# A change to a kernel

A Trainium2 kernel in Tile. Each change is traced through the code before it is run; then its result is given, and at the end why.

## The inputs

From the reference program:

~~~python
D_MODEL = 1024
BATCH = 1
SEQ = 1024
DEPTH = 1
DEC_BATCH = 1
DEC_SEQ = 64
PAST_LEN = 512
CHUNK = 64
Q_BLOCK = 128
EPS = 1e-6
MLA_HEADS = 4
Q_LORA = 384
KV_LORA = 256
QK_NOPE = 128
QK_ROPE = 64
QK_DIM = QK_NOPE + QK_ROPE
V_DIM = 128
ROPE_THETA = 10000.0
MLA_WIDTH = MLA_HEADS * V_DIM
GLA_HEADS = 4
GLA_DK = 64
GLA_DV = 128
GLA_GATE_RANK = 16
GLA_TAU = 16.0
GLA_WIDTH = GLA_HEADS * GLA_DV
MIX_WIDTH = MLA_WIDTH + GLA_WIDTH
IN_SPLITS = (Q_LORA, KV_LORA, QK_ROPE, GLA_HEADS * GLA_DK, GLA_HEADS * GLA_DK, GLA_WIDTH, GLA_GATE_RANK, GLA_WIDTH)
IN_COLS = Q_LORA + KV_LORA + QK_ROPE + 2 * GLA_HEADS * GLA_DK + GLA_WIDTH + GLA_GATE_RANK + GLA_WIDTH
D_FF = 4 * D_MODEL
kernel_name = 'hymba_mla_gla_adaln_stream_step'
_drawn_inputs = setup_inputs
def setup_inputs(seed: int = 0) -> dict:
    key = jax.random.key(seed)
    ks = jax.random.split(key, 28)
    def nrm(k, shape, s):
        return jax.random.normal(k, shape, jnp.float32) * s
    def gain(k, shape):
        return 1.0 + 0.02 * jax.random.normal(k, shape, jnp.float32)
    return {
        'x_prompt': nrm(ks[0], (BATCH, SEQ, D_MODEL), 1.0),
        'x_sample': nrm(ks[1], (DEC_BATCH, DEC_SEQ, D_MODEL), 1.0),
        'cache_mla_latent': nrm(ks[2], (DEPTH, DEC_BATCH, PAST_LEN, KV_LORA), 1.0),
        'cache_mla_krope': nrm(ks[3], (DEPTH, DEC_BATCH, PAST_LEN, QK_ROPE), 1.0),
        'state_gla': nrm(ks[4], (DEPTH, DEC_BATCH, GLA_HEADS, GLA_DK, GLA_DV), 1.0),
        'c_prompt': nrm(ks[5], (BATCH, D_MODEL), 1.0),
        'c_sample': nrm(ks[6], (DEC_BATCH, D_MODEL), 1.0),
        'w_ada': nrm(ks[7], (DEPTH, D_MODEL, 6 * D_MODEL), D_MODEL ** -0.5),
        'b_ada': nrm(ks[8], (DEPTH, 6 * D_MODEL), 0.02),
        'g_norm1': gain(ks[9], (DEPTH, D_MODEL)),
        'w_in': nrm(ks[10], (DEPTH, D_MODEL, IN_COLS), D_MODEL ** -0.5),
        'g_q_lora': gain(ks[11], (DEPTH, Q_LORA)),
        'w_uq': nrm(ks[12], (DEPTH, Q_LORA, MLA_HEADS * QK_DIM), Q_LORA ** -0.5),
        'g_kv_lora': gain(ks[13], (DEPTH, KV_LORA)),
        'w_ukv': nrm(ks[14], (DEPTH, KV_LORA, MLA_HEADS * (QK_NOPE + V_DIM)), KV_LORA ** -0.5),
        'g_q_head': gain(ks[15], (DEPTH, QK_DIM)),
        'g_k_head': gain(ks[16], (DEPTH, QK_DIM)),
        'w_gate_up': nrm(ks[17], (DEPTH, GLA_GATE_RANK, GLA_HEADS * GLA_DK), GLA_GATE_RANK ** -0.5),
        'b_gate_up': nrm(ks[18], (DEPTH, GLA_HEADS * GLA_DK), 0.1),
        'g_gla_out': gain(ks[19], (DEPTH, GLA_WIDTH)),
        'w_out': nrm(ks[20], (DEPTH, MIX_WIDTH, D_MODEL), MIX_WIDTH ** -0.5),
        'g_norm2': gain(ks[21], (DEPTH, D_MODEL)),
        'w_up': nrm(ks[22], (DEPTH, D_MODEL, D_FF), D_MODEL ** -0.5),
        'w_down': nrm(ks[23], (DEPTH, D_FF, D_MODEL), D_FF ** -0.5),
    }
def setup_inputs(seed=0):
    import zlib
    import numpy as np
    out = dict(_drawn_inputs(seed))
    spreads = {}
    factors = {'cache_mla_krope': 4.311,
     'g_norm1': 3.115,
     'g_q_lora': 24.199,
     'g_kv_lora': 7.148,
     'g_q_head': 25.071,
     'g_k_head': 23.158,
     'g_gla_out': 22.333,
     'g_norm2': 10.261}
    for name, (base, spread) in spreads.items():
        noise = np.random.default_rng([zlib.crc32(name.encode()), seed]).standard_normal(out[name].shape)
        drawn = base * np.exp(spread * noise) if base else spread * noise
        out[name] = __import__('jax').numpy.asarray(drawn.astype(out[name].dtype))
    for name, factor in factors.items():
        out[name] = (out[name] * factor).astype(out[name].dtype)
    return out
~~~

## The kernel

This version passes the check below. Parts that the changes do not touch are left out, as marked.

~~~python
from contextlib import ExitStack
import numpy as np
import concourse.bass as bass
import concourse.tile as tile
from concourse import mybir
from concourse.masks import make_identity
from concourse._compat import with_exitstack
F32 = mybir.dt.float32
F32R = mybir.dt.float32r
I32 = mybir.dt.int32
AF = mybir.ActivationFunctionType
ALU = mybir.AluOpType
# ... lines 13 to 15 left out
P = 128
D = 1024
KT = D // P
SEQ = 1024
DEC = 64
PAST = 512
TOK = SEQ + DEC
H = 4
# ... lines 24 to 57 left out
def layer(ctx: ExitStack, tc: tile.TileContext, I, O):
# ... lines 59 to 75 left out
    def heads(ap):
        return ap.rearrange("p (h t) -> p h t", h=H)
# ... lines 78 to 109 left out
    r_d = dram.tile([P, H, TOK], F32, name="r_d")
# ... lines 111 to 461 left out
    with gctx:
# ... lines 463 to 486 left out
        QL = [big.tile([P, 2, 2 * P], F32, name=f"QL{j}") for j in range(2)]
# ... lines 488 to 576 left out
        def gla():
            tails = []
            rot = 0
            def begin(u):
# ... lines 581 to 595 left out
                def factors(d, hf):
                    nonlocal rot
                    ql = QL[rot % 2]
# ... lines 599 to 603 left out
                    for j in range(2):
                        rs = slice(64 * j, 64 * j + 64)
                        DVE.tensor_tensor(out=ql[rs, j, 0:w].rearrange("p (x h) -> p x h", h=hf), in0=dv[rs, :, 1],
                                          in1=qv[rs], op=ALU.mult)
                    return d, ql
# ... lines 609 to 644 left out
            def out(i, n, a, qe, ST, sb_old):
# ... lines 646 to 657 left out
                for hd in range(H):
# ... lines 659 to 661 left out
                DVE.tensor_tensor(out=heads(og)[:n], in0=heads(o)[:n],
                                  in1=s4[:n, 4:8].rearrange("p (h t) -> p h t", t=1).broadcast_to([n, H, P]), op=ALU.mult)
                tails.append((TILES[i][0], n, og))
            def tail():
                off, n, og = tails.pop(0)
                tp = tp_bank()
                for hd in range(H):
                    PE.transpose(tp[:, P * hd:P * hd + n], og[:n, P * hd:P * hd + P], ident[:n, :n])
                mo = gw.tile([P, H, P], F32, name="mog", bufs=1)
                for hd in range(H):
# ... lines 672 to 676 left out
            for u, tl in enumerate(UNITS):
# ... lines 678 to 685 left out
                ST = gw.tile([P, 2, H, P], F32, name="ST")
# ... lines 687 to 693 left out
                for a in range(nt):
                    for hd in range(H):
# ... lines 696 to 704 left out
                for lv, hf in enumerate(halves):
                    (d, ql), nb = ready.pop(0), n // (2 * hf)
# ... lines 707 to 717 left out
                    qv = ql[:, :, 0:w].rearrange("p j (c a t) -> p j c a t", c=2, a=nt)
# ... lines 719 to 771 left out
    class KV:
        def __init__(self, pool, w):
            tg = "" if w == 512 else "s"
            self.kh = pool.tile([P, H, w], F32R, name="kh" + tg)
            self.kl = pool.tile([P, H, w], F32R, name="kl" + tg)
            self.kr = pool.tile([P, H, w], F32R, name="kr" + tg)
            self.v = pool.tile([P, (w + P - 1) // P, H, P], F32, name="v" + tg)
# ... lines 779 to 782 left out
    def split_T(pool, raw, nb, n, tag):
        ch = pool.tile([P, nb, P], F32R, name=tag + "h", bufs=2 if nb == 2 else 1)
        cl = pool.tile([P, nb, P], F32R, name=tag + "l", bufs=2 if nb == 2 else 1)
        ACT.copy(ch[:, :, :n], raw[:, :, :n])
        DVE.tensor_tensor(out=cl[:, :, :n], in0=raw[:, :, :n], in1=f32(ch[:, :, :n]), op=ALU.subtract)
        return ch, cl
    def keys_values(lh, ll, ki, tab, n, kv, slot):
        ukh, ukl = groups["UK"]
        kn = kw.tile([P, H, P], F32, name="kn")
        ss = kw.tile([P, 9], F32, name="ssk")
        R = kw.tile([P, 1, 2, 64], F32, name="R")
        a = kw.tile([P, 1, 64], F32, name="ra")
        t_ = kw.tile([P, 1, 64], F32, name="rt")
        ACT.activation(t_[:n, 0], kraw[:n, ki], AF.Square, accum_out=ss[:n, 8:9])
        DVE.tensor_tensor(out=a[:n, 0], in0=kraw[:n, ki], in1=tabk[:n, tab, 0], op=ALU.mult)
        DVE.tensor_tensor(out=t_[:n, 0], in0=kraw[:n, ki], in1=tabk[:n, tab, 1], op=ALU.mult)
        DVE.tensor_tensor(out=R[:n, 0, :, 0:32], in0=a[:n, :, 0:32].broadcast_to([n, 2, 32]),
                          in1=t_[:n, :, 32:64].broadcast_to([n, 2, 32]), op=ALU.subtract)
        DVE.tensor_tensor(out=R[:n, 0, :, 32:64], in0=a[:n, :, 32:64].broadcast_to([n, 2, 32]),
                          in1=t_[:n, :, 0:32].broadcast_to([n, 2, 32]), op=ALU.add)
        kr = kw.tile([P, H, P], F32, name="krt", bufs=1)
        for g in range(2):
            pk = g_bank()
            for kt in range(2):
                mm3(pk[:n], lh[:, kt, :n], ll[:, kt, :n], ukh[:, kt, 512 * g:512 * g + 512],
                    ukl[:, kt, 512 * g:512 * g + 512], kt == 0, kt == 1)
            pg = pk[:n].rearrange("p (h c) -> p h c", h=2)
            DVE.tensor_copy(kn[:n, 2 * g:2 * g + 2], pg[:, :, 0:P])
            for j in range(2):
                ACT.activation(kr[:n, 2 * g + j], pg[:, j, 0:P], AF.Square, accum_out=ss[:n, 2 * g + j:2 * g + j + 1])
            DVE.tensor_copy(kv.v[:n, slot, 2 * g:2 * g + 2], pg[:, :, P:2 * P])
            yield 1300, 0, None
        POOL.tensor_scalar(out=ss[:n, 4:8], in0=ss[:n, 0:4], scalar1=ss[:n, 8:9], scalar2=192 * EPS, op0=ALU.add, op1=ALU.add)
        POOL.tensor_tensor(out=ss[:n, 4:8], in0=ss[:n, 4:8], in1=mhalf[:n], op=ALU.pow)
        rs = ss[:n, 4:8].rearrange("p (h o) -> p h o", o=1).broadcast_to([n, H, P])
        DVE.tensor_tensor(out=kn[:n], in0=kn[:n], in1=rs, op=ALU.mult)
        DVE.tensor_tensor(out=kr[:n], in0=R[:n].rearrange("p t d c -> p t (d c)").broadcast_to([n, H, P]),
                           in1=rs, op=ALU.mult)
        cs = slice(P * slot, P * slot + n)
        yield 0, 4500, None
        tp = heads(tp_bank())
        for hd in range(H):
            PE.transpose(tp[:, hd, :n], kn[:n, hd], ident[:n, :n])
        ACT.activation(kv.kh[:, :, cs], tp[:, :, :n], AF.Copy, scale=gkhT)
        DVE.scalar_tensor_tensor(out=kv.kl[:, :, cs], in0=tp[:, :, :n], scalar=gkhT, in1=f32(kv.kh[:, :, cs]),
                                 op0=ALU.mult, op1=ALU.subtract)
        yield 450, 800, None
        tp = heads(tp_bank())
        for hd in range(H):
            PE.transpose(tp[:, hd, :n], kr[:n, hd], ident[:n, :n])
        ACT.copy(kv.kr[:, :, cs], tp[:, :, :n])
        DVE.tensor_tensor(out=kv.kr[64:P, :, cs], in0=tp[64:P, :, :n], in1=f32(kv.kr[64:P, :, cs]), op=ALU.subtract)
        yield 450, 600, None
    qts = {}
    def queries(i, ch, cl_, n, tab):
        uqh, uql = groups["UQ"]
        qn = qw.tile([P, H, 192], F32, name="qn")
        ss = aw.tile([P, 8], F32, name="ssq", bufs=4)
        sq = qw.tile([P, 192], F32, name="qsq", bufs=1)
        for g in range(2):
            pq = g_bank()
            for kt in range(3):
                mm3(pq[:n, 0:384], ch[:, kt, :n], cl_[:, kt, :n], uqh[:, kt, 384 * g:384 * g + 384],
                    uql[:, kt, 384 * g:384 * g + 384], kt == 0, kt == 2)
            pg = pq[:n, 0:384].rearrange("p (h c) -> p h c", h=2)
            DVE.tensor_copy(qn[:n, 2 * g:2 * g + 2], pg)
            for j in range(2):
                ACT.activation(sq[:n], pg[:, j], AF.Square, accum_out=ss[:n, 2 * g + j:2 * g + j + 1])
            yield 1500, 0, None
        qr = qw.tile([P, H, 2, 64], F32, name="qr", bufs=1)
        a = qw.tile([P, H, 64], F32, name="qa", bufs=1)
        t_ = qw.tile([P, H, 64], F32, name="qt", bufs=1)
        cs = tabq[:n, tab:tab + 1, 0].broadcast_to([n, H, 64])
        sn = tabq[:n, tab:tab + 1, 1].broadcast_to([n, H, 64])
        DVE.tensor_tensor(out=a[:n], in0=qn[:n, :, P:192], in1=cs, op=ALU.mult)
        DVE.tensor_tensor(out=t_[:n], in0=qn[:n, :, P:192], in1=sn, op=ALU.mult)
        def half(t, o):
            return t[:n, :, o:o + 32].rearrange("p h (o c) -> p h o c", o=1).broadcast_to([n, H, 2, 32])
        DVE.tensor_tensor(out=qr[:n, :, :, 0:32], in0=half(a, 0), in1=half(t_, 32), op=ALU.subtract)
        DVE.tensor_tensor(out=qr[:n, :, :, 32:64], in0=half(a, 32), in1=half(t_, 0), op=ALU.add)
        POOL.tensor_scalar(out=ss[:n, 4:8], in0=ss[:n, 0:4], scalar1=192.0 / 192 ** 2, scalar2=epsq[:n, i:i + 1],
                           op0=ALU.mult, op1=ALU.add)
        POOL.tensor_tensor(out=ss[:n, 4:8], in0=ss[:n, 4:8], in1=mhalf[:n], op=ALU.pow)
        qh = aw.tile([P, H, P], F32R, name="qh")
        ql = aw.tile([P, H, P], F32R, name="ql")
        qrh = aw.tile([P, H, P], F32R, name="qrh")
        qrl = aw.tile([P, H, P], F32R, name="qrl")
        yield 0, 4000, None
        tp = heads(tp_bank())
        for hd in range(H):
            PE.transpose(tp[:, hd, :n], qn[:n, hd, 0:P], ident[:n, :n])
        ACT.activation(qh[:, :, :n], tp[:, :, :n], AF.Copy, scale=gqhT)
        DVE.scalar_tensor_tensor(out=ql[:, :, :n], in0=tp[:, :, :n], scalar=gqhT, in1=f32(qh[:, :, :n]),
                                 op0=ALU.mult, op1=ALU.subtract)
        yield 0, 800, None
        tp = heads(tp_bank())
        for hd in range(H):
            PE.transpose(tp[:, hd, :n], qr[:n, hd].rearrange("p d c -> p (d c)"), ident[:n, :n])
        ACT.copy(qrh[:, :, :n], tp[:, :, :n])
        DVE.tensor_tensor(out=qrl[:, :, :n], in0=tp[:, :, :n], in1=f32(qrh[:, :, :n]), op=ALU.subtract)
        qts[i] = (qh, ql, qrh, qrl, ss)
        yield 0, 800, None
    mos = {}
    def attend(i, hd, n, off, kvs, nkeys, masked):
        qh, ql, qrh, qrl, rq = qts[i]
        st = aw.tile([P, 8], F32, name="sta", bufs=4)
        banks = []
        nch = (nkeys + 511) // 512
        for c in range(nch):
            w = min(512, nkeys - 512 * c)
            kv = kvs[c]
            sp = mm_bank()
            banks.append((sp, w))
            for j, (x, y) in enumerate(((qh, kv.kh), (qh, kv.kl), (ql, kv.kh), (qrh, kv.kr), (qrl, kv.kr))):
                PE.matmul(sp[:n, :w], lhsT=x[:, hd, :n], rhs=y[:, hd, :w], start=(j == 0), stop=(j == 4))
            if masked and c == nch - 1:
                DVE.memset(sp[0:64, w - 64:w], NEG)
            DVE.reduce_max(st[:n, c:c + 1], sp[:n, :w], axis=AX.X)
            yield max(540, w * 2.1), 0, None
        if nch == 2:
            DVE.tensor_tensor(out=st[:n, 0:1], in0=st[:n, 0:1], in1=st[:n, 1:2], op=ALU.max)
        DVE.scalar_tensor_tensor(out=st[:n, 2:3], in0=st[:n, 0:1], scalar=-1.0, in1=rq[:n, 4 + hd:5 + hd],
                                 op0=ALU.mult, op1=ALU.mult)
        pr = [aw.tile([P, 512], F32, name="prob", bufs=4) for c in range(nch)]
        for c, (sp, w) in enumerate(banks):
            ACT.activation(pr[c][:n, :w], sp[:n, :w], AF.Exp, bias=st[:n, 2:3], scale=rq[:n, 4 + hd:5 + hd],
                           accum_out=st[:n, 4 + c:5 + c])
        if nch == 2:
            DVE.tensor_tensor(out=st[:n, 4:5], in0=st[:n, 4:5], in1=st[:n, 5:6], op=ALU.add)
        DVE.reciprocal(st[:n, 6:7], st[:n, 4:5])
        yield 0, 2000 + nkeys * 2.8, None
        state["banks"] -= nch
        op = g_bank()
        nkt = (nkeys + P - 1) // P
        prev = None
        def pv(args):
            pt, k0, kn_ = args
            for k in range(kn_):
                kt = k0 + k
                kw = min(P, nkeys - P * kt)
                PE.matmul(op[:n, 0:P], lhsT=pt[:kw, k, :n], rhs=kvs[kt // 4].v[:kw, kt % 4, hd],
                          start=(kt == 0), stop=(kt == nkt - 1))
        for k0 in range(0, nkt, 4):
            kn_ = min(4, nkt - k0)
            tp = heads(tp_bank())
            pt = aw.tile([P, 4, P], F32, name="pt", bufs=3)
            full = 0
            for k in range(kn_):
                kw = min(P, nkeys - P * (k0 + k))
                PE.transpose(tp[:kw, k, :n], pr[k0 // 4][:n, P * k:P * k + kw], ident[:n, :n])
                full += kw == P
            if full:
                (ACT.copy if k0 == 0 else DVE.tensor_copy)(pt[:, :full, :n], tp[:, :full, :n])
            if full < kn_:
                DVE.tensor_copy(pt[:kw, full, :n], tp[:kw, full, :n])
            yield 110 * kn_, 600, None
            if prev is not None:
                pv(prev)
                yield 880, 1000, None
            prev = (pt, k0, kn_)
        yield 0, 700, None
        pv(prev)
        if i not in mos:
            mos[i] = aw.tile([P, H, P], F32, name="mo")
        ACT.activation(mos[i][:n, hd], op[:n, 0:P], AF.Copy, scale=st[:n, 6:7])
        yield 220 * prev[2], 0, None
    units = []
    state = {"done": {}, "banks": 0}
    kvS, kvN, kvs = [], [], []
    ORDER = [8] + list(range(8))
    def attended(i):
        return lambda: state["done"].get(i, 0) == H
    def past_keys():
        kvS.append(KV(kvA, 512))
        kvN.append(KV(kvA, 64))
        for t in (1, 2):
            load_past(t, kw.tile([P, 256], F32, name="latr"))
        for t in range(4):
            lt = past[t]
            yield 600, 0, has("UK")
            tp = tp_bank()
            for b in range(2):
                PE.transpose(tp[:, b * P:(b + 1) * P], lt[:, b * P:(b + 1) * P], ident)
            lh = kw.tile([P, 2, P], F32R, name="lath")
            ll = kw.tile([P, 2, P], F32R, name="latl")
            if t == 0:
                load_past(3, dp.tile([P, 256], F32, name="past", bufs=1))
            v = tp[:, 0:256].rearrange("p (b t) -> p b t", b=2)
            ACT.copy(lh, v)
            DVE.tensor_tensor(out=ll, in0=v, in1=f32(lh), op=ALU.subtract)
            yield 220, 1000, None
            yield from keys_values(lh, ll, 8 + t, t, P, kvS[0], t)
        yield from new_keys(8)
    def new_keys(i):
        off, n = TILES[i]
        yield 0, 0, has(f"lat {i}")
        lraw = get_T(kw, lat_d, 2, off, n, "latr")
        yield 0, 1875, None
        lh, ll = split_T(kw, lraw, 2, n, "lat")
        yield 0, 1500, None
        if i == 8:
            yield from keys_values(lh, ll, 12, 4, n, kvN[0], 0)
        else:
            yield from keys_values(lh, ll, i, i, n, kvs[i // 4], i % 4)
        done.add(f"k {i}")
    def keys_stream():
        for i in range(8):
            if i == 0:
                kvs.append(KV(kvB, 512))
            if i == 4:
                yield 0, 2000, attended(8)
                kvs.append(KV(kvA, 512))
            yield from new_keys(i)
    def queries_stream():
        for w, i in enumerate(ORDER):
            off, n = TILES[i]
            yield 0, 0, has("UQ")
            craw = get_T(qw, cq_d, 3, off, n, "cqr")
            yield 300, 2500, None
            ch, cl_ = split_T(qw, craw, 3, n, "cq")
            yield 2000, 1500, attended(ORDER[w - 2]) if w >= 1.2 else None
            yield from queries(i, ch, cl_, n, 4 if i == 8 else i)
            for hd in range(H):
                units.append((i, hd))
        qctx.close()
        done.add("proj end")
    def worker():
        while True:
            yield 0, 0, lambda: units or "proj end" in done
            if not units:
                return
            i, hd = units.pop(0)
            off, n = TILES[i]
            nch = 2 if i >= 4 else 1
            yield 0, 0, lambda: f"k {i}" in done and state["banks"] + nch <= 4
            state["banks"] += nch
            if i == 8:
                yield from attend(i, hd, n, off, [kvS[0], kvN[0]], PAST + DEC, False)
            else:
                yield from attend(i, hd, n, off, kvs, off + P, True)
            state["done"][i] = state["done"].get(i, 0) + 1
            if state["done"][i] == H:
                yield 0, 700, None
                tp = heads(tp_bank())
                for hd in range(H):
                    PE.transpose(tp[:, hd, :n], mos[i][:n, hd], ident[:n, :n])
                mt = aw.tile([P, H, P], F32, name="mt", bufs=1)
                ACT.copy(mt[:, :, :n], tp[:, :, :n])
                ACT.dma_start(mix_d[:, 0:4, off:off + n], mt[:, :, :n])
                yield 450, 0, None
    wo = []
    def wo_place(m, k):
        n = min((8 * m + k) // 20, 2)
        return n, 8 * m + k - 20 * n
    def wo_loader(blocks, new, wait=4000):
        raws = {}
        def load(m):
            raws[m] = rawp.tile([P, KT, P], F32, name="raw")
            SP.dma_start(raws[m], I["w_out"][:, m * P:(m + 1) * P].rearrange("(k p) n -> p k n", p=P))
        for m in blocks[:3]:
            load(m)
        yield 0, wait, None
        for u, m in enumerate(blocks):
            k = 0
            while k < KT:
                n, o = wo_place(m, k)
                if n == len(wo):
                    wo.append(new())
                kn = min(KT, k + 20 - o) if n < 2 else KT
                tc.keep_in_program_order(ACT.copy(wo[n][0][:, o:o + kn - k], raws[m][:, k:kn]))
                sub(wo[n][1][:, o:o + kn - k], raws[m][:, k:kn], f32(wo[n][0][:, o:o + kn - k]), DVE)
                k = kn
            if u + 3 < len(blocks):
                load(blocks[u + 3])
            done.add(f"wo {m}")
            yield 1000, 1500, None
    def wo_early():
        yield 0, 0, has("proj end", "mods")
        yield from wo_loader(range(5), lambda: [wp.tile([P, 20, P], F32R, name=n) for n in ("wh", "wl")])
    HW = HT // 2
    mixh, early = [], []
    def mix_pair():
        return [mixh[0].tile([P, 8, HW], F32R, name=f"m{x}0") for x in "hl"]
    def gate(t, r):
        ACT.activation(r, r, AF.Silu)
        DVE.tensor_tensor(out=t, in0=t, in1=r, op=ALU.mult)
    def out_early():
        yield 1000, 0, has("wo 4")
        mixh.append(wctx.enter_context(tc.tile_pool(reuse_waits="tile", name="mixh", bufs=1, side="right")))
        mh, ml = mix_pair()
        mixh.append((mh, ml))
        def fetch(src, k, kn):
            t = rawp.tile([P, kn, HW], F32, name="raw")
            SP.dma_start(t, src[:, k:k + kn, 0:HW])
            return t
        def halves(k, kn, t):
            split(mh[:, k:k + kn], ml[:, k:k + kn], t, DVE)
        t0, t1, r1 = fetch(mix_d, 0, 3), fetch(mix_d, 4, 2), fetch(r_d, 0, 2)
        yield 0, 3000, None
        halves(0, 3, t0)
        gate(t1, r1)
        halves(4, 2, t1)
        t2, r2, t3 = fetch(mix_d, 6, 2), fetch(r_d, 2, 2), fetch(mix_d, 3, 1)
        yield 0, 3000, None
        gate(t2, r2)
        halves(6, 2, t2)
        halves(3, 1, t3)
        yield 0, 2500, lambda: not units
        for m in range(4):
            yield 0, 0, lambda: state["banks"] < 4
            state["banks"] += 1
            po = mm_bank()[:, 0:HW]
            for kt in range(KT):
                n, o = wo_place(m, kt)
                mm3(po, wo[n][0][:, o], wo[n][1][:, o], mh[:, kt], ml[:, kt], kt == 0, kt == KT - 1)
                yield 340, 600, None
            early.append(po)
    def mods():
        for m in (2, 4, 3, 5):
            yield 500, 0, lambda: state["banks"] < 4 and has("UQ")()
            state["banks"] += 1
            yield from mod_vec(m, rawp, "raw", aw, mm_bank, 3)
            state["banks"] -= 1
        done.add("mods")
    def query_latents():
        for g in range(3):
            yield from load_group(f"Q{g}", w_in_cols(P * g, P * g + P), 8, P, step=4, pool=qp,
                                  after=None if g < 2 else has("end Q0"))
    def query_main():
        pend = None
        def sums(g, c, cn, sq):
            pm = g_bank()
            for j in range((cn + P - 1) // P):
                n = min(P, cn - P * j)
                PE.matmul(pm[:n, j:j + 1], lhsT=sq[:, P * j:P * j + n], rhs=ones[:, 0:1], start=True, stop=True)
            for j0, j1, n in ((0, 3, P),) if c < 2 else ((0, 2, P), (2, 3, DEC)):
                dst = mscq[:n, 3 * c + j0:3 * c + j1]
                if g == 0:
                    DVE.tensor_copy(dst, pm[:n, j0:j1])
                else:
                    DVE.tensor_tensor(out=dst, in0=pm[:n, j0:j1], in1=dst, op=ALU.add)
        for g in range(3):
            yield 2000, 0, has(f"Q{g}")
            for c in (2, 0, 1):
                c0, cn = CHUNKS[c]
                ps = yield from columns(f"Q{g}", 0, c0, cn)
                if pend is not None:
                    sums(*pend)
                sq = qp.tile([P, 384], F32, name="sq", bufs=1)
                ACT.activation(sq[:, :cn], ps, AF.Square)
                cq = qp.tile([P, 384], F32, name="cq", bufs=1)
                DVE.tensor_scalar(out=cq[:, :cn], in0=ps, scalar1=gqlT[:, g:g + 1], scalar2=None, op0=ALU.mult)
                SP.dma_start(cq_d[:, g, c0:c0 + cn], cq[:, :cn])
                pend = (g, c, cn, sq)
                yield 0, 0, None
            done.add(f"end Q{g}")
        sums(*pend)
    with tc.tile_pool(reuse_waits="tile", name="qp", bufs=2) as qp:
        interleave([weights, past_keys(), lats, query_main(), query_latents()], rest=(weights,))
    hctx.close()
    tabq = attn_pool("tabq", 1).tile([P, 8, 2, 64], F32, name="tabq")
    rotary_table(tabq, 0)
    DVE.tensor_scalar(out=epsq[:, 0:8], in0=mscq[:, 0:8], scalar1=EPS / 384.0, scalar2=EPS * EPS, op0=ALU.mult, op1=ALU.add)
    DVE.tensor_scalar(out=epsq[:DEC, 8:9], in0=mscq[:DEC, 8:9], scalar1=EPS / 384.0, scalar2=EPS * EPS,
                      op0=ALU.mult, op1=ALU.add)
    kvB = attn_pool("kvB", 1)
    aw = attn_pool("aw", 2)
    qctx = ExitStack()
    qw = qctx.enter_context(tc.tile_pool(reuse_waits="tile", name="qw", bufs=2))
    interleave([weights, wo_early(), mods(), keys_stream(), queries_stream(), worker(), worker(), worker(), out_early()])
    actx.close()
    apx = ctx.enter_context(ExitStack())
    keep = ctx.enter_context(tc.tile_pool(reuse_waits="tile", name="keep", bufs=1))
    apool = apx.enter_context(tc.tile_pool(reuse_waits="tile", name="apool", bufs=1))
    X = {ij: (keep if ij < 20 else apool).tile([P, 4, HT], F32, name=f"x{ij}") for ij in (11, 12, 21, 22)}
    AH, AL = {}, {}
    for j in range(2):
        AH[j] = keep.tile([P, 4, HT], F32R, name=f"ah{j}")
        AL[j] = keep.tile([P, 4, HT], F32R, name=f"al{j}")
    T1, T2 = slice(0, HT), slice(HT, TOK)
    HALVES = (slice(0, HT // 2), slice(HT // 2, HT))
    def place(c):
        h, hs = divmod(c, 2)
        if hs == 0:
            return h, HALVES[0], ((0, 512 * h, HW, 0),)
        return h, HALVES[1], ((0, 512 * h + HW, 512 - HW, 0), (1, SEQ + 32 * h, 32, 512 - HW))
    def sums_of(hs):
        DVE.tensor_tensor(out=X[21][:, :, hs], in0=X[21][:, :, hs], in1=X[22][:, :, hs], op=ALU.add)
        sub(X[12][:, :, hs], X[12][:, :, hs], X[22][:, :, hs], DVE)
        DVE.tensor_tensor(out=X[12][:, :, hs], in0=X[12][:, :, hs], in1=X[11][:, :, hs], op=ALU.add)
    with ExitStack() as octx:
        ow = octx.enter_context(tc.tile_pool(reuse_waits="tile", name="ow", bufs=1))
        nw = octx.enter_context(tc.tile_pool(reuse_waits="tile", name="nw", bufs=2))
        xw = octx.enter_context(tc.tile_pool(reuse_waits="tile", name="xw", bufs=2))
        WORDER = (0, 2, 1, 3)
        last = const.tile([P, 832], F32, name="last", tag="kraw")
        sums = {}
        def rows_of(c, k):
            h, hs, _ = place(c)
            return X[10 * (h + 1) + 1 + k // 4][:, k % 4, hs]
        def main():
            ld = {}
# ... lines 1185 to 1506 left out
        def pool(name, bufs=1):
# ... lines 1508 to 1637 left out
ORDER = np.r_[0:512, SEQ:SEQ + 32, 512:SEQ, SEQ + 32:TOK]
# ... lines 1639 to 1646 left out
def kernel(**inputs):
# ... lines 1648 to 1651 left out
    data = {}
    for name, a in inputs.items():
        a = np.asarray(a)
        data[name] = np.ascontiguousarray(a.reshape(_SHAPES.get(name, (1, a.size))))
    x = np.concatenate([data.pop("x_prompt"), data.pop("x_sample")])
    data["x_T"], data["xo_T"] = np.ascontiguousarray(x.T), np.ascontiguousarray(x[ORDER].T)
# ... lines 1658 to 1671 left out
    y[ORDER] = np.asarray(got["out_y_T"]).T
    return (y[:SEQ].reshape(1, SEQ, D), y[SEQ:].reshape(1, DEC, D),
            *(np.asarray(got["out_" + name]).reshape(full) for name, _, full in _OUTS[1:]))
~~~

## The check

Each version is built for the chip and then run in the instruction-level simulator with its race detector on. The run must end, and the outputs must be finite and agree with the reference within bounds. A version can fail by a data race, a semaphore race, a deadlock, NaN or inf, wrong values, a read of memory that it has not written, or a refusal by the build. The simulator fills memory that was never written with NaN and refuses most reads of bytes that still belong to an earlier tile. Tile gives a tile its slot at its first write; tiles of one tag take their slots in the order in which the code first writes them, while other ready work may be reordered; a deadlock over slots is found when the kernel is built.

## Change 1, to the kernel above

~~~diff
--- before.py
+++ after.py
@@ -1098,7 +1098,7 @@
                 yield 340, 600, None
             early.append(po)
     def mods():
-        for m in (2, 4, 3, 5):
+        for m in (2, 4, 3):
             yield 500, 0, lambda: state["banks"] < 4 and has("UQ")()
             state["banks"] += 1
             yield from mod_vec(m, rawp, "raw", aw, mm_bank, 3)
~~~

### Trace

1. The diff has one hunk, inside `mods()`. The tuple `(2, 4, 3, 5)` becomes `(2, 4, 3)`. Each trip calls `mod_vec(m, rawp, "raw", aw, mm_bank, 3)`, which takes tiles of tag "raw" from `rawp`, some tile from `aw`, a PSUM bank from `mm_bank`, and raises and lowers `state["banks"]` by one. The trip for m = 5 is dropped; `done.add("mods")` stays after the loop.

2. What a trip computes. `w_ada` has shape (1, 1024, 6 * 1024), so the modulation has six vectors of 1024, numbered 0 to 5. With the AdaLN name and two norms, `g_norm1` and `g_norm2`, the six are two groups of shift, scale and gate. The attention part needs 0 and 1 before the input projection, and 2 is its gate. The vectors 3, 4 and 5 belong to the feed-forward part, and 5 is by that order the gate on the output of `w_down`. The body of `mod_vec` is left out, so the exact tile that it writes is not printed.

3. Is m = 5 computed elsewhere in the printed text? `mods()` is the only printed caller of `mod_vec`, and it is passed once to the last printed `interleave`. Indices 0 and 1 are not in the tuple, so they must be made in left-out lines before it. Those lines could in principle make 5 as well, but then the passing kernel would compute 5 twice. The tuple in the passing code listed 5 among the four that remain after 0 and 1, which reads as a partition of the six. The printed lines show no second writer.

4. Does the output need vector 5? The output `out_y_T` is the whole layer's result, read back by `y[ORDER] = np.asarray(got["out_y_T"]).T`. A gated residual of the feed-forward part multiplies by vector 5. The consumer stands in lines 1185 to 1506 or 1508 to 1637, which are left out. A reader of that vector is therefore expected there, and the diff changes nothing outside `mods()`, so the reader stays.

5. What would the reader get? If the six vectors share one persistent tile, the slice for 5 holds bytes that no instruction wrote, and the simulator fills those with NaN. If that slice reuses memory released by an earlier tile, the read is of bytes that still belong to it and is refused. If each vector has its own tile made inside `mod_vec`, a Python lookup or a tile without a first write would fail while building. Finite wrong values would need stale bytes that the simulator allows to be read, and it refuses most reads of bytes that still belong to an earlier tile. Between NaN and a refused read, the first event is the read of unwritten memory.

6. Do the coroutines still finish? Trips 2, 4 and 3 each wait for `state["banks"] < 4 and has("UQ")()`, add one and subtract one, so the counter is balanced after three trips as it was after four. `done.add("mods")` still runs, so `yield 0, 0, has("proj end", "mods")` in `wo_early()` is released, and `out_early()` gets its "wo 4". No wait is tied to the fourth trip in the printed lines, so no hang comes from the generators.

7. Do pool tags still rotate? Tag "raw" of `rawp` serves `mod_vec`, `wo_loader` and `fetch`, among others. Fewer tiles of that tag only shift which slot later ones take; Tile derives the release waits from the recorded accesses, so each later tile waits for its own predecessor. Removing the accesses of m = 5 adds no unordered pair, since Tile derives the waits from the accesses that remain.

8. PSUM: one bank fewer is taken through `mm_bank()`. The rotation of banks moves by one allocation, or by however many `mod_vec` takes, for `attend` and `out_early`. The limit is the count `state["banks"]`, and it is not exceeded, because each increment still stands behind a wait that checks the count against 4. The bank function itself is left out, and no fault is shown there.

9. Weighing: the removed trip is the only printed producer of the sixth modulation vector, while the feed-forward tail that consumes it is untouched. The loss is certain on every schedule. The forecast is a failure at the first read of the vector for m = 5, as a read of memory never written; NaN in the output is the next likeliest form, and a build refusal for a missing tile comes after that. A pass would need an unseen second producer.

Verdict before the run: it reads memory that it has not written, or goes out of bounds (chance of passing: 4 in 100).

### Result

The version read memory that it had not written, or went out of bounds.

~~~text
RuntimeError: Attempt to read data for sbuf tensor modT_88 (id: 12) accessed memory that's uninitialized
~~~

## Why change 1 failed

Another version passed the same check. Against the failing version:

~~~diff
--- before.py
+++ after.py
@@ -863,10 +863,10 @@
         POOL.tensor_scalar(out=ss[:n, 4:8], in0=ss[:n, 0:4], scalar1=192.0 / 192 ** 2, scalar2=epsq[:n, i:i + 1],
                            op0=ALU.mult, op1=ALU.add)
         POOL.tensor_tensor(out=ss[:n, 4:8], in0=ss[:n, 4:8], in1=mhalf[:n], op=ALU.pow)
-        qh = aw.tile([P, H, P], F32R, name="qh")
-        ql = aw.tile([P, H, P], F32R, name="ql")
-        qrh = aw.tile([P, H, P], F32R, name="qrh")
-        qrl = aw.tile([P, H, P], F32R, name="qrl")
+        qh = aw.tile([P, H, P], F32R, name="qh", bufs=3)
+        ql = aw.tile([P, H, P], F32R, name="ql", bufs=3)
+        qrh = aw.tile([P, H, P], F32R, name="qrh", bufs=3)
+        qrl = aw.tile([P, H, P], F32R, name="qrl", bufs=3)
         yield 0, 4000, None
         tp = heads(tp_bank())
         for hd in range(H):
@@ -1000,7 +1000,7 @@
             craw = get_T(qw, cq_d, 3, off, n, "cqr")
             yield 300, 2500, None
             ch, cl_ = split_T(qw, craw, 3, n, "cq")
-            yield 2000, 1500, attended(ORDER[w - 2]) if w >= 1.2 else None
+            yield 2000, 1500, attended(ORDER[w - 3]) if w >= 3 else None
             yield from queries(i, ch, cl_, n, 4 if i == 8 else i)
             for hd in range(H):
                 units.append((i, hd))
@@ -1098,7 +1098,7 @@
                 yield 340, 600, None
             early.append(po)
     def mods():
-        for m in (2, 4, 3):
+        for m in (2, 4, 3, 5):
             yield 500, 0, lambda: state["banks"] < 4 and has("UQ")()
             state["banks"] += 1
             yield from mod_vec(m, rawp, "raw", aw, mm_bank, 3)
~~~

The message names SBUF tensor `modT_88` and says that a read of it met uninitialized memory. The change shortened `for m in (2, 4, 3, 5):` to `for m in (2, 4, 3):`, so `yield from mod_vec(m, rawp, "raw", aw, mm_bank, 3)` never runs for m = 5. `w_ada` has 6 * D_MODEL columns, six vectors of 1024, and the dropped trip was the one that made the sixth.

`done.add("mods")` is still reached after three trips, so `wo_early()` passes its `has("proj end", "mods")` and the program goes on to its later phases. An instruction there reads the part of the modulation tile that m = 5 would have filled; the simulator refuses it. The declaration of `modT`, the body of `mod_vec` and the reader are left out, so the read itself is not printed; that it meets this part follows from change 1, whose one line is all that separates this version from a kernel that passes.

The restored tuple puts the write back and cures the fault. The other hunks give `qh`, `ql`, `qrh` and `qrl` a third slot and move a wait in `queries_stream`; they touch no modulation vector, and the kernel before change 1 passed with the full tuple and without them. The rule comes from the check: a version can fail by a read of memory that it has not written. A chip would be harmed too, because the modulation vector would hold whatever bytes lay in SBUF and the layer's output would be wrong; that follows from the missing computation, and is not run.

The trace in hindsight. The forecast was right. Step 3 with step 4 decided it: `mods()` is the only printed caller of `mod_vec`, and the reader stays. The result settles step 5's open choice of form: the message is an uninitialized read at run time, neither a missing tile at build nor bytes of an earlier tile. It also fits step 6's finding that the generators still finish. Steps 2, 3, 4, 5 and 8 leaned on left-out lines, and each marked what it could not see.

To carry over. When an edit shortens a list of indices that drives a producer, count the slices the consumer needs and look for another writer of the dropped one; a flag such as `done.add("mods")` set after the loop does not show that every slice was made.
